# A change to a kernel

A Trainium2 kernel in raw Bass. Each change is traced through the code before it is run; then its result is given, and at the end why.

## The inputs

From the reference program:

~~~python
D_MODEL = 2048
BATCH = 1
SEQ = 256
DEPTH = 1
PLE_DIM = 256
A_HEADS = 16
A_KV_GROUPS = 4
A_REP = A_HEADS // A_KV_GROUPS
HEAD_DIM = 64
A_WIDTH = A_HEADS * HEAD_DIM
A_KV_WIDTH = A_KV_GROUPS * HEAD_DIM
CMP_LEN = 32
CMP_STRIDE = 16
CMP_RATIO = CMP_LEN // CMP_STRIDE
SEL_BLOCK = 64
SEL_TOP_N = 16
WINDOW = 512
Q_BLOCK = 128
FORCE_BONUS = 1000.0
B_WIDTH = D_MODEL // 2
B_GROUPS = 8
B_GROUP_DIM = B_WIDTH // B_GROUPS
B_CHUNK = 128
N_BRANCHES = 2
NEG = -1e30
EPS = 1e-6
IN_SPLITS = [A_WIDTH,
             6 * A_KV_WIDTH,
             3 * A_HEADS,
             A_WIDTH,
             2 * B_WIDTH,
             B_WIDTH,
             N_BRANCHES * D_MODEL]
IN_WIDTH = int(sum(IN_SPLITS))
SPLIT_IDX = [int(c) for c in np.cumsum(IN_SPLITS)[:-1]]
DEPTH_2 = 2
N_META = 16
GRID_W = 64
EPS_2 = 1e-5
N_EVEN = (DEPTH_2 + 1) // 2
N_ODD = DEPTH_2 // 2
SSD_HEAD_DIM = 64
SSD_WIDTH = D_MODEL
SSD_HEADS = SSD_WIDTH // SSD_HEAD_DIM
SSD_GROUPS = 8
SSD_STATE = 128
def setup_inputs(seed=0):
    out = dict(first_inputs(seed))
    for name, value in second_inputs(seed + 1).items():
        if name != "x":
            out[name + "_2"] = value
    return out
def setup_inputs(seed=0):
    import zlib
    import numpy as np
    out = dict(_drawn_inputs(seed))
    spreads = {}
    factors = {'cmp_pe_k': 8.0,
     'cmp_w1_k': 3.673,
     'cmp_w2_k': 3.627,
     'cmp_pe_v': 5.703,
     'ln_v_g': 7.526,
     'ln_v_b': 8.0,
     'sgu_b': 4.974,
     'e_norm_g_2': 3.155,
     'e_conv_b_2': 3.18,
     'e_ssd_norm_g_2': 4.87,
     'e_dw_b_2': 7.323,
     'e_ln_g_2': 8.0,
     'e_ln_b_2': 8.0,
     'o_norm_g_2': 8.0,
     'o_rpb_2': 8.0,
     'final_norm_g_2': 22.166,
     'e_D_2': 37.911}
    for name, (base, spread) in spreads.items():
        noise = np.random.default_rng([zlib.crc32(name.encode()), seed]).standard_normal(out[name].shape)
        drawn = base * np.exp(spread * noise) if base else spread * noise
        out[name] = __import__('jax').numpy.asarray(drawn.astype(out[name].dtype))
    for name, factor in factors.items():
        out[name] = (out[name] * factor).astype(out[name].dtype)
    return out
~~~

## The kernel

This version passes the check below. Parts that the changes do not touch are left out, as marked.

~~~python
from contextlib import ExitStack
import concourse.bass as bass
from concourse import mybir
F = mybir.dt.float32
R = mybir.dt.float32r
ALU = mybir.AluOpType
ACT = mybir.ActivationFunctionType
AX = mybir.AxisListType
ds = bass.ds
P = 128
D = 2048
DT = D // P
S1 = 256
META = 16
T2 = S1 + META
# ... lines 16 to 18 left out
HEADS, GROUPS = 16, 4
# ... lines 20 to 23 left out
BW = 1024
BG = 8
EPS1 = 1e-6
SH, SG, SN = 32, 8, 128
K5, K31 = 5, 31
EPS2 = 1e-5
# ... lines 30 to 40 left out
(R_NORM, R_FINAL, R_ENORM, R_SSD, R_ONORM, R_FNORM, R_LNG, R_LNB, R_DWB, R_LNV) = range(10)
R_DW = 10
R_CW = R_DW + K31
R_CB = R_CW + 2 * K5
R_META = R_CB + 2
NROW = R_META + META
CH = 2048
# ... lines 48 to 57 left out
        self.name, self.its, self.chunks, self.pairs, self.c0, self.p0 = name, its, chunks, pairs, c0, p0
        self.end = c0 + chunks
        self.ppi = pairs // its if its else pairs
ST = {}
_c = _p = 0
for _n, _i, _k, _q in _STREAMS:
    ST[_n] = Stream(_n, _i, _k, _q, _c, _p)
    _c += _k
    _p += _q
CHUNKS = _c
# ... lines 68 to 74 stand in the diff
for _n, _k in _SPLITS:
    SPL[_n] = (_g, _k)
    _g += _k
LO_ENGINE = {"gg": "pool", "xs": "pool", "bc": "pool", "z2": "pool"}
# ... lines 79 to 91 left out
    def do(self, ins):
        ins.then_inc(self.sem, 1)
        self.n += 1
    def sync(self, back=0):
        self.eng.wait_ge(self.sem, self.n - back)
def build(nc, A, out):
    with ExitStack() as ctx:
# ... lines 99 to 101 left out
        def S(name):
            if name not in sems:
                sems[name] = ctx.enter_context(nc.semaphore(name))
            return sems[name]
        raw = [sb(f"raw{i}", [P, CH]) for i in range(RING)]
        whi = [sb(f"whi{i}", [P, CH], R) for i in range(2)]
        wlo = [sb(f"wlo{i}", [P, CH], R) for i in range(2)]
        MH = sb("op_hi", [P, DT, T2], R)
        ML = sb("op_lo", [P, DT, T2], R)
        RES = sb("residual", [P, DT, T2])
        PC = sb("param_cols", [P, DT, NROW])
        ident = sb("ident", [P, P])
        ones = sb("ones", [P, P])
        triF = sb("tri_f", [P, P])
        triB = sb("tri_b", [P, P])
        rstd = sb("rstd", [P, T2])
        ms = sb("ms", [P, T2])
        slopes = sb("slopes", [P, HEADS])
        nslopes = sb("nslopes", [P, HEADS])
# ... lines 121 to 125 left out
        ps = ctx.enter_context(nc.psum_tensor("ps", [P, 8, 512], F))
        def ar(off, *dims):
            n = 1
            for d in dims:
                n *= d
            assert off + n <= AN, (off, dims)
            v = arena[:, off:off + n]
            if len(dims) == 1:
                return v
            names = "abcd"[:len(dims)]
            kw = {names[i]: dims[i] for i in range(len(dims))}
            return v.rearrange(f"p ({' '.join(names)}) -> p {' '.join(names)}", **kw)
        SQX = ar(16724, 2, 4, T2)
# ... lines 139 to 165 left out
        ZA = ar(13440, 8, S1)
        UV = ar(15488, 16, S1)
        Vv = ar(17536, 8, S1)
        ZB = ar(7168, 8, S1)
# ... lines 170 to 175 left out
        GA = ar(2048, 16, S1)
        GB = ar(9216, 16, S1)
        PLEb = ar(15488, 16, S1)
# ... lines 179 to 184 stand in the diff
        XS = ar(4352, DT, T2)
        ZB2 = ar(8704, DT, T2)
# ... lines 187 to 200 left out
        dtN = sb("dt_nat", [P, 3, 2 * SH])
        cN = sb("cum_nat", [P, 3, 2 * SH])
        sp = [ar(15240 + 192 * i, 3, 2 * SH) for i in range(6)]
        aN = ar(15240 + 192 * 6, 3, 2 * SH)
        alog = ar(15240 + 192 * 7, 2 * SH)
        dtb = ar(15240 + 192 * 7 + 64, 2 * SH)
        CF = ar(13056 + 4352, 2, T2)
        TMP = ar(16724, 2, 2, T2)
        CS = ar(20080, T2)
        SQZ = ar(17812, 3, 2, T2)
        YRS = ar(19444, T2)
# ... lines 212 to 249 left out
        hi_ready, half_done = S("hi_ready"), S("half_done")
        lo_sem = {"dve": S("lo_dve"), "pool": S("lo_pool")}
        acc_free = S("acc_free")
        src_ready, mh_ready, ml_ready = S("src_ready"), S("mh_ready"), S("ml_ready")
# ... lines 254 to 261 left out
        def lo_wait(eng, c, n):
            who, count = LO[2 * c + n]
            eng.wait_ge(lo_sem[who], count)
# ... lines 265 to 321 left out
        def multiply(pe, s, i, n, NT, off=0, tile0=0, need=None):
# ... lines 323 to 328 left out
            lo_wait(pe, c, n)
            for k in range(8):
                t = tile0 + 8 * (i % cpp) + k
                if need is not None and n == 0 and j == 0:
                    g0, groups = SPL[need]
                    per = 8 * cpp // groups
                    if (t - tile0) % per == 0:
                        pe.wait_ge(ml_ready, g0 + (t - tile0) // per + 1)
                wh = hi8[c % 2][:, k, n * P:(n + 1) * P]
                wl = lo8[c % 2][:, k, n * P:(n + 1) * P]
                xh, xl = MH[:, t, off:off + NT], ML[:, t, off:off + NT]
                o = ps[:, b + n, 0:NT]
                nc.tensor.matmul(o, wh, xh, start=(i % cpp == 0 and k == 0), stop=False)
                nc.tensor.matmul(o, wh, xl, start=False, stop=False)
                mm = nc.tensor.matmul(o, wl, xh, start=False, stop=(i % cpp == cpp - 1 and k == 7))
            mm.then_inc(half_done, 1)
        def stream_pe(pe, name, NT=S1, off=0, tile0=0, need=None, lo=0, hi=None):
            s = ST[name]
# ... lines 347 to 352 stand in the diff
            pe.wait_ge(acc_free, s.p0 - 1)
            for h in range(2):
                lo_wait(pe, c, h)
            wh = whi[c % 2][:, 0:DT * n].rearrange("p (t n) -> p t n", t=DT)
            wl = wlo[c % 2][:, 0:DT * n].rearrange("p (t n) -> p t n", t=DT)
            for i, (tok, m) in enumerate(toks):
                o = ps[0:m, 2 * (s.p0 % 2), n * i:n * i + n]
                for t in range(DT):
                    xh, xl = MH[:, t, tok:tok + m], ML[:, t, tok:tok + m]
                    nc.tensor.matmul(o, xh, wh[:, t, :], start=(t == 0), stop=False)
                    nc.tensor.matmul(o, xl, wh[:, t, :], start=False, stop=False)
                    mm = nc.tensor.matmul(o, xh, wl[:, t, :], start=False, stop=(t == DT - 1))
            mm.then_inc(half_done, 2)
        def pairof(par):
            return slice(2 * par, 2 * par + 2)
        def split_op_act(act, name, src, hi, per, free_at=0, only=None):
            g0, n = SPL[name]
            if free_at:
                act.wait_ge(half_done, 2 * free_at)
            for g in range(n) if only is None else [only]:
                act.wait_ge(src_ready, g0 + g + 1)
                nc.scalar.activation(hi(g), src(g), ACT.Copy).then_inc(mh_ready, 1)
        def split_op_dve(dve, name, src, hi, lo, g):
            g0, n = SPL[name]
            dve.wait_ge(mh_ready, g0 + g + 1)
            nc.vector.tensor_tensor(lo(g), src(g), hi(g).bitcast(F), ALU.subtract).then_inc(ml_ready, 1)
        def op(t, NT, n=4, tile0=0, off=0):
# ... lines 380 to 386 stand in the diff
                if by_group is not None:
                    act.wait_ge(by_group, g + 1)
                if e or g >= 2:
                    act.wait_ge(norm_sqfree, 4 * e + g - 1)
                nc.scalar.activation(SQX[:, g % 2, :, 0:NT], src(g), ACT.Square).then_inc(norm_sq, 1)
            act.wait_ge(norm_ms, e + 1)
            nc.scalar.activation(rstd[:, 0:NT], ms[:, 0:NT], ACT.Sqrt).then_inc(norm_rt, 1)
        def norm_pe(pe, name, NT, bank=4):
            e = NORM[name]
            for g in range(4):
                pe.wait_ge(norm_half, 4 * e + g + 1)
                for t in range(2):
                    mm = nc.tensor.matmul(ps[:, bank, 0:NT], ones[:, :], SQX[:, g % 2, t, 0:NT],
                                          start=(g == 0 and t == 0), stop=(g == 3 and t == 1))
                mm.then_inc(norm_sqfree, 1)
        def norm_dve(dve, v, name, NT, eps, bank=4, width=D):
            e = NORM[name]
            for g in range(4):
                dve.wait_ge(norm_sq, 4 * e + g + 1)
                nc.vector.tensor_tensor(SQX[:, g % 2, 0:2, 0:NT], SQX[:, g % 2, 0:2, 0:NT], SQX[:, g % 2, 2:4, 0:NT],
                                        ALU.add).then_inc(norm_half, 1)
            dve.wait_ge(norm_sqfree, 4 * e + 4)
            nc.vector.tensor_scalar(ms[:, 0:NT], ps[:, bank, 0:NT], 1.0 / width, eps, ALU.mult,
                                    ALU.add).then_inc(norm_ms, 1)
            dve.wait_ge(norm_rt, e + 1)
            v.do(nc.vector.reciprocal(rstd[:, 0:NT], rstd[:, 0:NT]))
            v.sync()
        def apply_dve(dve, v, name, src, row, NT, off=0, dst=None):
            g0, _ = SPL[name]
            at = (lambda g: SQX[:, g % 2, :, 0:NT]) if dst is None else dst
            for g in range(5):
                if g < 4:
                    if g >= 2 and dst is None:
                        dve.wait_ge(ml_ready, g0 + g - 1)
                    for t in range(4):
                        ins = nc.vector.scalar_tensor_tensor(
                            out=at(g)[:, t, :], in0=src(g)[:, t, :], scalar=PC[:, 4 * g + t, row:row + 1],
                            in1=rstd[:, 0:NT], op0=ALU.mult, op1=ALU.mult)
                    ins.then_inc(src_ready, 1)
                if g >= 1:
                    split_op_dve(dve, name, at, op(MH, NT), op(ML, NT), g - 1)
        sq_done, sq_used, sq_total = S("sq_done"), S("sq_used"), S("sq_total")
        def hi_scaled(act, name, src, row, g, free_at):
            g0, _ = SPL[name]
# ... lines 431 to 436 left out
        def lo_scaled(dve, name, src, row, g):
            g0, _ = SPL[name]
            dve.wait_ge(mh_ready, g0 + g + 1)
            for t in range(4 * g, 4 * g + 4):
                x = src(t)
                NT = x.shape[-1]
# ... lines 443 to 461 left out
        def _(sp_eng):
# ... lines 463 to 535 left out
        def _(pool):
            g = Steps(pool, S("pool_step"))
            def side(name):
                stream_side(pool, "pool", name)
# ... lines 540 to 545 left out
            g.do(nc.gpsimd.memset(ones[:, :], 1.0))
            g.sync()
            diag(ident, ALU.is_equal, 1)
            diag(triF, ALU.is_ge, 1)
            diag(triB, ALU.is_ge, -1)
# ... lines 551 to 558 stand in the diff
                g.sync()
                pool.sem_inc(S("w1_zeroed"), 1)
# ... lines 561 to 567 left out
            pool.wait_ge(ml_ready, sum(SPL["h1"]))
# ... lines 569 to 633 left out
        def _(act):
            a = Steps(act, S("act_step"))
            def side(name, evac=None, **kw):
                stream_side(act, "act", name, evac, **kw)
# ... lines 638 to 642 left out
            def copy_to(dst, fn, NT, scale=1.0):
                def evac(j, par):
                    nc.scalar.activation(tiles(dst, j), ps[:, pairof(par), 0:NT], fn,
                                         scale=scale).then_inc(acc_free, 1)
                return evac
            def via_tmp(fn, name, NT):
                def evac(j, par):
                    if TMPC[name] + j >= 2:
                        act.wait_ge(S("tmp_used"), TMPC[name] + j - 1)
                    nc.scalar.activation(TMP[:, par, :, 0:NT], ps[:, pairof(par), 0:NT], fn).then_inc(acc_free, 1)
                return evac
# ... lines 654 to 704 left out
            def zuz_to(j):
                t = 2 * j
                dst = ZA[:, t:t + 2] if t < 8 else UV[:, t - 8:t - 6] if t < 24 else ZB[:, t - 24:t - 22]
# ... lines 708 to 736 left out
            for m in range(mg.chunks):
# ... lines 738 to 741 left out
                if m % 2 == 1:
                    j = m // 2
                    pair_wait(act, mg, j)
                    dst = GA[:, 2 * j:2 * j + 2] if j < 8 else GB[:, 2 * j - 16:2 * j - 14]
                    nc.scalar.activation(dst, ps[:, pairof((mg.p0 + j) % 2), 0:S1],
                                         ACT.Copy if j < 8 else ACT.Sigmoid).then_inc(acc_free, 1)
# ... lines 748 to 753 left out
                if m == 3:
                    nc.scalar.activation(ZB, ZB, ACT.Silu).then_inc(S("zb_silu"), 1)
# ... lines 756 to 763 stand in the diff
                if m == 9:
                    for i in range(4):
                        act.wait_ge(S("vn_psum"), i + 1)
                        nc.scalar.activation(VN[:, i // 2, 4 * (i % 2):4 * (i % 2) + 4, :],
                                             ps[:, 4 + i, :].rearrange("p (a n) -> p a n", a=4), ACT.Copy).then_inc(S("vn_ready"), 1)
                if m == 17:
                    act.wait_ge(acc_free, mg.p0 + 8)
                    nc.scalar.activation(GA, GA, ACT.Sigmoid).then_inc(S("ga_sig"), 1)
            split_op_act(act, "p", lambda gg: pT, lambda gg: PH, 1, ST["merge"].end)
            s = ST["ple"]
            for i in range(2):
                for j in range(4 * i, 4 * i + 4):
                    act.wait_ge(S("ple_psum"), j + 1)
                    nc.scalar.activation(PLEb[:, 2 * j:2 * j + 2, :], ps[:, pairof((s.p0 + j) % 2), 0:S1], ACT.Copy).then_inc(acc_free, 1)
# ... lines 778 to 790 left out
            def x1_early(i):
                if i == 15:
                    for gq in range(2):
                        split_op_act(act, "x1", op(RES, S1, off=META), op(MH, S1), 4, ST["out1"].end - 1, only=gq)
            side("out1", pre=x1_early)
            for gq in range(2, 4):
# ... lines 797 to 819 stand in the diff
                x = XS[:, 2 * j:2 * j + 2, :]
                nc.scalar.activation(x, x, ACT.Silu).then_inc(S("xbc_ready"), 1)
# ... lines 822 to 828 left out
            def zb2_to(G):
                def evac(par):
                    dst = ZB2.rearrange("p (h i) n -> p i h n", h=2)[:, ds(G + 0, 1)].rearrange("p a h n -> p (a h) n")
                    nc.scalar.activation(dst, ps[:, pairof(par), 0:T2], ACT.Copy).then_inc(acc_free, 1)
                return evac
            for it in range(SG // 2):
                for gg in range(2):
# ... lines 836 to 838 left out
                    nc.scalar.activation(XST, XS[:, ds(G * 2 + 0, 2), :], ACT.Copy).then_inc(S("staged"), 1)
# ... lines 840 to 878 left out
                nc.scalar.dma_start(bias_dram[:, :, row, :], bass.AP(tab_dram.tensor, row * P + GRID - 1,
                                                                     [[7 * P, SH], [-1, GRID], [1, GRID]])).then_inc(S("bias_stored"), 16)
# ... lines 881 to 888 stand in the diff
                        act.wait_ge(norm_sqfree, 4 * cf + g - 1)
                        nc.scalar.activation(SQX[:, g % 2, :, :], op(GU, T2)(g), ACT.Square).then_inc(norm_sq, 1)
                if i == 5:
                    act.wait_ge(norm_ms, cf + 1)
                    nc.scalar.activation(rstd[:, :], ms[:, :], ACT.Sqrt).then_inc(norm_rt, 1)
# ... lines 894 to 921 left out
            def vo_copies(tq):
                for kt in range(3):
                    i = 3 * tq + kt
                    act.wait_ge(S("vo_psum"), i + 1)
                    n = P if kt < 2 else META
                    nc.scalar.activation(VO[0:n, kt, 512 * tq:512 * tq + 512], ps[0:n, 4 + i % 4, :],
# ... lines 928 to 935 stand in the diff
            kq, z3 = ST["kq"], ST["z3"]
            def soft_exp(U):
# ... lines 938 to 943 left out
            def pt_copies(U):
# ... lines 945 to 947 left out
                nc.scalar.activation(PT2[0:META], ps[0:META, 7, 0:S1].rearrange("p (e n) -> p e n", e=2), ACT.Copy).then_inc(S("n_pt"), 1)
# ... lines 949 to 978 left out
        def _(dve):
            v = Steps(dve, S("dve_step"))
            V = nc.vector
            def side(name, evac=None, **kw):
                stream_side(dve, "dve", name, evac, **kw)
# ... lines 984 to 986 left out
            def tl(j, base=0):
                return slice(base + 2 * j, base + 2 * j + 2)
            v.do(V.memset(small[:, :], 0.0))
            v.sync()
            for n in ("n_acc", "rows_used"):
                dve.sem_inc(S(n), SEED)
            halves(dve, "dve", 0)
            halves(dve, "dve", 1)
            for i in range(8):
                dve.wait_ge(S("xT_psum"), i + 1)
                V.tensor_copy(RES[:, 2 * i:2 * i + 2, META:T2],
                              ps[:, 4 + i % 4, :].rearrange("p (a n) -> p a n", a=2)).then_inc(S("xT_copied"), 1)
            for i in range(4):
                dve.wait_ge(S("pc_psum"), i + 1)
# ... lines 1001 to 1007 stand in the diff
                dve.wait_ge(S(f"w1_landed_{'kv'[j]}"), 96)
# ... lines 1009 to 1111 left out
            for m in range(mg.chunks):
                halves(dve, "dve", mg.c0 + m + 2)
                if m == 1:
                    for i in range(2):
                        dve.wait_ge(S("wst_psum"), i + 1)
                        V.tensor_tensor(WST[:, 4 * i:4 * i + 4, :], ps[:, 6 + i, :].rearrange("p (a n) -> p a n", a=4),
                                        triF[:, :].unsqueeze(1).to_broadcast([P, 4, P]), ALU.mult).then_inc(S("wst_ready"), 1)
                if m == 2:
                    dve.wait_ge(S("v_sum"), 1)
                    v.do(V.tensor_scalar(ms[:, 0:S1], ps[:, 4, 0:S1], 1.0 / BW, None, ALU.mult))
                    v.sync()
# ... lines 1123 to 1131 stand in the diff
                    for t in range(8):
                        v.do(V.scalar_tensor_tensor(out=Vv[:, t, :], in0=Vv[:, t, :], scalar=PC[:, t, R_LNV:R_LNV + 1],
                                                    in1=rstd[:, 0:S1], op0=ALU.mult, op1=ALU.mult))
# ... lines 1135 to 1138 left out
                if m == 8:
                    v.sync()
                    for t in range(8):
                        V.tensor_scalar(Vv[:, t, :], Vv[:, t, :], PC[:, 8 + t, R_LNV:R_LNV + 1], None, ALU.add).then_inc(S("v_normed"), 1)
# ... lines 1143 to 1192 left out
            def add_res(NT, off=0, name=None):
                def evac(j, par):
                    r = RES[:, tl(j), off:off + NT]
                    ins = V.tensor_tensor(r, r, ps[:, pairof(par), 0:NT], ALU.add).then_inc(acc_free, 1)
                return evac
            def out1(j, par):
                add_res(S1, META)(j, par)
                if j % 2 == 1:
                    dve.wait_ge(acc_free, ST["out1"].p0 + j + 1)
                    dve.sem_inc(src_ready, 1)
# ... lines 1203 to 1208 left out
            side("out1", out1, pre=x1_early)
            for gq in range(2, 4):
                x1_lo(gq)
            def ple_add(j, par):
                t = tl(j)
# ... lines 1214 to 1233 stand in the diff
                    dve.wait_ge(acc_free, s.p0 + j + 1)
                    d = dst[:, tl(j), 0:NT]
# ... lines 1236 to 1254 stand in the diff
                    if d == 0 and i:
                        V.memset(TRI[:, 0, i, 0:P * i], 0.0)
# ... lines 1257 to 1285 stand in the diff
                mid = K31 // 2
                def w(tap):
                    return PC[:, tile, R_DW + tap:R_DW + tap + 1]
# ... lines 1289 to 1296 left out
                for n in range(cuts[part], cuts[part + 1]):
                    d = taps[n] - mid
                    lo, hi = max(0, -d), T2 - max(0, d)
# ... lines 1300 to 1302 left out
                if part == 3:
                    v.sync()
                    v.do(V.scalar_tensor_tensor(out=x, in0=x, scalar=w(mid), in1=acc[0], op0=ALU.mult, op1=ALU.add))
                    v.sync()
                    v.do(V.scalar_tensor_tensor(out=x, in0=acc[1], scalar=PC[:, tile, R_DWB:R_DWB + 1], in1=x, op0=ALU.add, op1=ALU.add))
                    v.sync()
# ... lines 1309 to 1321 stand in the diff
                V.tensor_copy(CF[0:SH, d, :], ps[0:SH, 4 + d, 0:T2]).then_inc(S("cum_rows_ready"), 1)
            def conv5(name, half):
                def evac(j, par):
                    def col(k, c):
                        return PC[:, 2 * j + k, c:c + 1]
# ... lines 1327 to 1330 left out
                    for tap in (0, 1, 3, 4):
                        d = tap - 2
                        lo, hi = max(0, -d), T2 - max(0, d)
# ... lines 1334 to 1343 left out
            side("xs", conv5("xs", 0), extra=conv_tile(4))
# ... lines 1345 to 1418 left out
            def z2_times(j, par):
                times(XS, "z2", T2)(j, par)
                if j % 2 == 1:
                    dve.wait_ge(S("tmp_used"), TMPC["z2"] + j + 1)
                    dve.sem_inc(src_ready, 1)
# ... lines 1424 to 1433 left out
            ya_lo(3)
            v.sync()
# ... lines 1436 to 1443 stand in the diff
                V.tensor_tensor(YT, ps[:, pairof(par), 0:T2], YRS.unsqueeze(1).to_broadcast([P, 2, T2]), ALU.mult).then_inc(acc_free, 1)
                dve.wait_ge(acc_free, ST["oa"].p0 + j + 1)
                r = RES[:, tl(j), 0:T2]
                v.do(V.tensor_tensor(r, r, YT, ALU.add))
                v.sync()
            cf = NORM["cf"]
            def cf_half(g):
                dve.wait_ge(norm_sq, 4 * cf + g + 1)
                V.tensor_tensor(SQX[:, g % 2, 0:2, :], SQX[:, g % 2, 0:2, :], SQX[:, g % 2, 2:4, :],
                                ALU.add).then_inc(norm_half, 1)
# ... lines 1454 to 1498 left out
            def ob_add(j, par):
                add_res(T2)(j, par)
                if j % 2 == 1:
                    dve.wait_ge(acc_free, ST["ob"].p0 + j + 1)
                    dve.sem_inc(src_ready, 1)
# ... lines 1504 to 1509 left out
            side("ob", ob_add, pre=ob_pre)
# ... lines 1511 to 1513 left out
            h3_lo(3)
# ... lines 1515 to 1522 stand in the diff
                V.scalar_tensor_tensor(out=dst[:, tl(j), 0:NT], in0=ps[:, pairof(p % 2), 0:NT], scalar=by,
                                       in1=rstd[:, off:off + NT].unsqueeze(1).to_broadcast([P, 2, NT]),
                                       op0=ALU.mult, op1=ALU.mult).then_inc(acc_free, 1)
            def v_evac(j, par):
# ... lines 1527 to 1605 left out
        def _(pe):
            T = nc.tensor
# ... lines 1608 to 1769 left out
            for i in range(2):
                c = s.c0 + i
                wh = whi[c % 2][:, :].rearrange("p (t n) -> p t n", t=2)
                wl = wlo[c % 2][:, :].rearrange("p (t n) -> p t n", t=2)
                for j in range(4):
                    pr = 4 * i + j
                    pe.wait_ge(acc_free, s.p0 + pr - 1)
                    if j % 2 == 0:
                        lo_wait(pe, c, j // 2)
                    for n in range(2):
                        o = ps[:, 2 * ((s.p0 + pr) % 2) + n, 0:S1]
                        cc = slice((2 * j + n) * P, (2 * j + n + 1) * P)
                        for k in range(2):
                            T.matmul(o, wh[:, k, cc], PH[:, k, :], start=(k == 0), stop=False)
                            T.matmul(o, wh[:, k, cc], PL[:, k, :], start=False, stop=False)
                            mm = T.matmul(o, wl[:, k, cc], PH[:, k, :], start=False, stop=(k == 1))
                    mm.then_inc(S("ple_psum"), 1)
                    if j % 2 == 1:
                        pe.wait_ge(S("ple_psum"), pr + 1)
                        pe.sem_inc(half_done, 1)
# ... lines 1790 to 1808 stand in the diff
                    n = P if i < 2 else META
                    mm = T.transpose(ps[0:n, 4, 64 * i + SH * d:64 * i + SH * d + SH], CF[0:SH, d, P * i:P * i + n], ident[0:SH, 0:SH])
            mm.then_inc(S("cn_psum"), 1)
            stream_pe(pe, "bc", NT=T2)
# ... lines 1813 to 1845 left out
            cf = NORM["cf"]
# ... lines 1847 to 1952 left out
~~~

## The check

Each version is built for the chip and then run in the instruction-level simulator with its race detector on. The run must end, and the outputs must be finite and agree with the reference within bounds. A version can fail by a data race, a semaphore race, a deadlock, NaN or inf, wrong values, a read of memory that it has not written, or a refusal by the build. The simulator fills memory that was never written with NaN and refuses most reads of bytes that still belong to an earlier tile. The race detector takes semaphore waits and drains, with what follows from them, as order. Queue order serves between TensorE's matmuls and transposes, except in the row-tile case below; on another engine it does not order a compute instruction's write after an earlier compute instruction's read, whatever the distance. It also counts as data races, when nothing orders them, two engines on one PSUM bank and 32-partition quadrant, reads included; two matmuls from different row tiles of one tiling mode into one bank and quadrant; and two Pool instructions in which different Q7 cores both read or both write the same 16 partitions, the cores being counted from each operand's start partition. A wait on an engine's compute instruction covers its earlier compute instructions. Most reads of SBUF or PSUM bytes last written under another tensor's name are refused, padding included.

## Change 1, to the kernel above

~~~diff
--- before.py
+++ after.py
@@ -68,7 +68,7 @@
 STREAM_OF = [n for n, _, k, _ in _STREAMS for _j in range(k)]
 NATURAL = {"gate": 48, "dt": 64}
 KIND = [n if n in NATURAL or n == "ple" else "" for n in STREAM_OF]
-_SPLITS = [("h1", 4), ("p", 1), ("oa1", 4), ("ob1", 4), ("merged", 4), ("x1", 4), ("h2", 4), ("ya", 4),
+_SPLITS = [("h1", 4), ("p", 1), ("oa1", 4), ("ob1", 4), ("merged", 4), ("x1", 4), ("h2", 4), ("h2s", 4), ("ya", 4),
            ("yb", 4), ("h3", 4), ("o3", 4)]
 SPL = {}
 _g = 0
@@ -179,6 +179,12 @@
         G2 = ar(0, 16, S1)
         pnat = ar(0, 2, PLE)
         pT = ar(512, 2, S1)
+        SQP = ar(9216, 3, 2, 2, S1)
+        MEG = ar(14688, DT, META)
+        SQM = ar(14944, DT, META)
+        FEG = ar(20336, DT)
+        H2S = ar(8704, DT, T2)
+        DTF = ar(4352, T2)
         PH, PL = MH[:, 8:10, 0:S1], ML[:, 8:10, 0:S1]
         GU = ar(0, DT, T2)
         XBC = ar(4352, 32, T2)
@@ -347,6 +353,21 @@
             for i in range(lo, s.chunks if hi is None else hi):
                 for n in range(2):
                     multiply(pe, s, i, n, NT, off, tile0, need)
+        def narrow(pe, name, n, NT):
+            s = ST[name]
+            c = s.c0
+            pe.wait_ge(acc_free, s.p0 - 1)
+            for h in range(2):
+                lo_wait(pe, c, h)
+            wh = whi[c % 2][:, 0:DT * n].rearrange("p (t n) -> p t n", t=DT)
+            wl = wlo[c % 2][:, 0:DT * n].rearrange("p (t n) -> p t n", t=DT)
+            o = ps[0:n, 2 * (s.p0 % 2), 0:NT]
+            for t in range(DT):
+                xh, xl = MH[:, t, 0:NT], ML[:, t, 0:NT]
+                nc.tensor.matmul(o, wh[:, t, :], xh, start=(t == 0), stop=False)
+                nc.tensor.matmul(o, wh[:, t, :], xl, start=False, stop=False)
+                mm = nc.tensor.matmul(o, wl[:, t, :], xh, start=False, stop=(t == DT - 1))
+            mm.then_inc(half_done, 2)
         def natural(pe, name, toks, n):
             s = ST[name]
             c = s.c0
@@ -380,7 +401,7 @@
             return lambda g: t[:, tile0 + n * g:tile0 + n * (g + 1), off:off + NT]
         norm_sq, norm_sqfree = S("norm_sq"), S("norm_sqfree")
         norm_half, norm_ms, norm_rt = S("norm_half"), S("norm_ms"), S("norm_rt")
-        NORM = {n: i for i, n in enumerate(["h1", "fin1", "h2", "cf", "fin2"])}
+        NORM = {n: i for i, n in enumerate(["h1", "cf", "fin2"])}
         def norm_act(act, name, src, NT, by_group=None):
             e = NORM[name]
             for g in range(4):
@@ -551,8 +572,7 @@
             for h in range(HEADS):
                 sl = 2.0 ** (-8.0 * (h + 1) / HEADS)
                 nc.gpsimd.memset(slopes[:, h:h + 1], sl)
-                ins = nc.gpsimd.memset(nslopes[:, h:h + 1], -sl)
-            ins.then_inc(S("slopes_ready"), 1)
+                nc.gpsimd.memset(nslopes[:, h:h + 1], -sl)
             def zero_w1(j):
                 g.do(nc.gpsimd.memset(W1[j], 0.0))
                 g.do(nc.gpsimd.memset(W2[j], 0.0))
@@ -756,8 +776,8 @@
                     act.wait_ge(S("v_centred"), 1)
                     nc.scalar.activation(SQv, Vv, ACT.Square).then_inc(S("v_sq"), 1)
                 if m == 5:
-                    act.wait_ge(S("v_ms"), 1)
-                    nc.scalar.activation(rstd[:, 0:S1], ms[:, 0:S1], ACT.Sqrt).then_inc(S("v_rt"), 1)
+                    act.wait_ge(S("factor_ms"), 1)
+                    nc.scalar.activation(rstd[:, 0:S1], ms[:, 0:S1], ACT.Sqrt).then_inc(S("factor_rt"), 1)
                 if m == 6:
                     act.wait_ge(S("wst_psum"), 2)
                     nc.scalar.dma_start(pnat, A["p"][0, 0].rearrange("(t p) n -> p t n", p=P)).then_inc(S("p_landed"), 16)
@@ -797,23 +817,69 @@
                 split_op_act(act, "x1", op(RES, S1, off=META), op(MH, S1), 4, ST["out1"].end, only=gq)
             def pgate(j, par):
                 nc.scalar.activation(tiles(G2, j), ps[:, pairof(par), 0:S1], ACT.Sigmoid).then_inc(acc_free, 1)
-            side("pgate", pgate)
-            act.wait_ge(S("x2_ready"), 1)
-            norm_act(act, "fin1", op(RES, S1, off=META), S1)
-            act.wait_ge(S("block2_in"), 1)
+            def x2_squares(j):
+                act.wait_ge(S("x2_done"), j + 1)
+                if j >= 3:
+                    act.wait_ge(S("x2_summed"), j - 2)
+                slot = 0 if j == 0 else 1 + j % 2
+                nc.scalar.activation(SQP[:, slot, 0], RES[:, 2 * j:2 * j + 2, META:T2], ACT.Square)
+                for k in range(2):
+                    t = 2 * j + k
+                    ins = nc.scalar.activation(SQP[:, slot, 1, k], RES[:, t, META:T2], ACT.Square, scale=PC[:, t, R_FINAL:R_FINAL + 1])
+                ins.then_inc(S("x2_squared"), 1)
+            def h2_hi(gq, free_at):
+                g0, _ = SPL["h2"]
+                act.wait_ge(half_done, 2 * free_at)
+                act.wait_ge(S("gains_ready"), 1)
+                act.wait_ge(src_ready, g0 + gq + 1)
+                nc.scalar.activation(MH[:, 4 * gq:4 * gq + 4, 0:META], MEG[:, 4 * gq:4 * gq + 4], ACT.Copy)
+                for t in range(4 * gq, 4 * gq + 4):
+                    ins = nc.scalar.activation(MH[:, t, META:T2], RES[:, t, META:T2], ACT.Copy, scale=FEG[:, t:t + 1])
+                ins.then_inc(mh_ready, 1)
+            def pgate_pre(i):
+                if i == 1:
+                    nc.scalar.activation(SQM, RES[:, :, 0:META], ACT.Square).then_inc(S("x2_squared"), 1)
+                if i % 2 == 0 and i >= 4:
+                    x2_squares(i // 2 - 2)
+                if i == 15:
+                    h2_hi(0, ST["pgate"].end - 1)
+                    h2_hi(1, ST["pgate"].end - 1)
+            side("pgate", pgate, pre=pgate_pre)
+            x2_squares(6)
+            x2_squares(7)
+            h2_hi(2, ST["pgate"].end)
+            h2_hi(3, ST["pgate"].end)
+            act.wait_ge(S("x2_done"), 8)
             nc.scalar.dma_start(dtb, bass.AP(A["e_dt_bias_2"].tensor, 0, [[0, P], [1, 2 * SH]])).then_inc(S("dt_params"), 16)
             nc.scalar.dma_start(alog, bass.AP(A["e_A_log_2"].tensor, 0, [[0, P], [1, 2 * SH]])).then_inc(S("dt_params"), 16)
-            norm_act(act, "h2", op(RES, T2), T2, S("block2_in"))
-            split_op_act(act, "h2", lambda gg: SQX[:, gg % 2], op(MH, T2), 4, ST["pgate"].end)
-            side("gv", copy_to(GU, ACT.Copy, T2))
+            def r12_roots(i):
+                if i == 0:
+                    act.wait_ge(S("factor_ms"), 2)
+                    nc.scalar.activation(rstd[:, :], rstd[:, :], ACT.Sqrt, scale=1.0 / D)
+                    nc.scalar.activation(ms[:, META:T2], ms[:, META:T2], ACT.Sqrt).then_inc(S("factor_rt"), 1)
+            side("gv", extra=r12_roots)
             one("dt")
-            act.wait_ge(S("dtr_ready"), 1)
-            act.wait_ge(S("dt_params"), 32)
-            nc.scalar.activation(sp[1], sp[0], ACT.Abs).then_inc(S("sp_abs"), 1)
-            act.wait_ge(S("sp_abs"), 1)
-            nc.scalar.activation(sp[1], sp[1], ACT.Exp, scale=-1.0).then_inc(S("sp_exp"), 1)
-            nc.scalar.activation(alog, alog, ACT.Exp).then_inc(S("sp_exp"), 1)
-            side("gg", via_tmp(ACT.Sigmoid, "gg", T2))
+            def gg_sigmoid(i):
+                if i == 1:
+                    softplus_exp()
+                if i % 2 == 1:
+                    act.wait_ge(acc_free, ST["gg"].p0 + i // 2 + 1)
+                    t_ = TMP[:, (ST["gg"].p0 + i // 2) % 2]
+                    nc.scalar.activation(t_, t_, ACT.Sigmoid).then_inc(S("gg_sig"), 1)
+            def softplus_exp():
+                act.wait_ge(S("dtr_ready"), 1)
+                act.wait_ge(S("dt_params"), 32)
+                nc.scalar.activation(sp[1], sp[0], ACT.Abs).then_inc(S("sp_abs"), 1)
+                act.wait_ge(S("sp_abs"), 1)
+                nc.scalar.activation(sp[1], sp[1], ACT.Exp, scale=-1.0).then_inc(S("sp_exp"), 1)
+                nc.scalar.activation(alog, alog, ACT.Exp).then_inc(S("sp_exp"), 1)
+            def h2s_early(i):
+                if i == 15:
+                    for gq in range(2):
+                        split_op_act(act, "h2s", op(H2S, T2), op(MH, T2), 4, ST["gg"].end - 1, only=gq)
+            side("gg", pre=h2s_early, extra=gg_sigmoid)
+            for gq in range(2, 4):
+                split_op_act(act, "h2s", op(H2S, T2), op(MH, T2), 4, ST["gg"].end, only=gq)
             side("xs")
             act.wait_ge(acc_free, ST["bc"].p0)
             def silu_xs(j, par):
@@ -881,8 +947,8 @@
             cf = NORM["cf"]
             def cf_steps(i):
                 if i == 0:
-                    act.wait_ge(S("ya_ms"), 1)
-                    nc.scalar.activation(YRS, YRS, ACT.Sqrt).then_inc(S("ya_rt"), 1)
+                    act.wait_ge(S("factor_ms"), 3)
+                    nc.scalar.activation(YRS, YRS, ACT.Sqrt).then_inc(S("factor_rt"), 1)
                 if i in (1, 3):
                     for g in (i - 1, i):
                         act.wait_ge(S("cf_centred"), g + 1)
@@ -928,8 +994,8 @@
                                          ACT.Copy).then_inc(S("vo_ready"), 1)
             def v_extra(i):
                 if i == 0:
-                    act.wait_ge(S("h3_ms"), 1)
-                    nc.scalar.activation(rstd[:, :], ms[:, :], ACT.Sqrt).then_inc(S("h3_rt"), 1)
+                    act.wait_ge(S("factor_ms"), 4)
+                    nc.scalar.activation(rstd[:, :], ms[:, :], ACT.Sqrt).then_inc(S("factor_rt"), 1)
                 if i in (4, 8, 12):
                     vo_copies(i // 4 - 1)
             side("v", extra=v_extra)
@@ -1001,7 +1067,7 @@
                 V.tensor_copy(PC[:, 4 * i:4 * i + 4, :],
                               ps[:, 4 + i, 0:4 * NROW].rearrange("p (a n) -> p a n", a=4)).then_inc(S("pc_ready"), 1)
             dve.wait_ge(S("pc_ready"), 4)
-            V.tensor_copy(RES[:, :, 0:META], PC[:, :, R_META:NROW]).then_inc(S("meta_ready"), 1)
+            V.tensor_copy(RES[:, :, 0:META], PC[:, :, R_META:NROW])
             norm_dve(dve, v, "h1", S1, EPS1)
             apply_dve(dve, v, "h1", op(RES, S1, off=META), R_NORM, S1)
             def blocks(j):
@@ -1123,9 +1189,9 @@
                     V.tensor_tensor(Vv, Vv, ms[:, 0:S1].unsqueeze(1).to_broadcast([P, 8, S1]), ALU.subtract).then_inc(S("v_centred"), 1)
                 if m == 4:
                     dve.wait_ge(S("v_var"), 1)
-                    V.tensor_scalar(ms[:, 0:S1], ps[:, 5, 0:S1], 1.0 / BW, EPS1, ALU.mult, ALU.add).then_inc(S("v_ms"), 1)
+                    V.tensor_scalar(ms[:, 0:S1], ps[:, 5, 0:S1], 1.0 / BW, EPS1, ALU.mult, ALU.add).then_inc(S("factor_ms"), 1)
                 if m == 5:
-                    dve.wait_ge(S("v_rt"), 1)
+                    dve.wait_ge(S("factor_rt"), 1)
                     v.do(V.reciprocal(rstd[:, 0:S1], rstd[:, 0:S1]))
                 if m == 6:
                     v.sync()
@@ -1214,20 +1280,75 @@
                 dve.wait_ge(acc_free, ST["pgate"].p0 + j + 1)
                 v.do(V.tensor_tensor(PLEb[:, t, :], PLEb[:, t, :], G2[:, t, :], ALU.mult))
                 v.sync()
-                v.do(V.tensor_tensor(RES[:, t, META:T2], RES[:, t, META:T2], PLEb[:, t, :], ALU.add))
-            side("pgate", ple_add)
+                V.tensor_tensor(RES[:, t, META:T2], RES[:, t, META:T2], PLEb[:, t, :], ALU.add).then_inc(S("x2_done"), 1)
+                if j % 2 == 1:
+                    dve.wait_ge(S("x2_done"), j + 1)
+                    dve.sem_inc(src_ready, 1)
+            def x2_sum(j):
+                dve.wait_ge(S("x2_squared"), j + 2)
+                if j >= 2:
+                    dve.wait_ge(S("x2_summed"), j - 1)
+                V.tensor_tensor(SQP[:, 0], SQP[:, 0], SQP[:, 1 + j % 2], ALU.add).then_inc(S("x2_summed"), 1)
+            def h2_lo(gq):
+                g0, _ = SPL["h2"]
+                dve.wait_ge(mh_ready, g0 + gq + 1)
+                V.tensor_tensor(ML[:, 4 * gq:4 * gq + 4, 0:META], MEG[:, 4 * gq:4 * gq + 4], MH[:, 4 * gq:4 * gq + 4, 0:META].bitcast(F), ALU.subtract)
+                for t in range(4 * gq, 4 * gq + 4):
+                    ins = V.scalar_tensor_tensor(out=ML[:, t, META:T2], in0=RES[:, t, META:T2], scalar=FEG[:, t:t + 1],
+                                                 in1=MH[:, t, META:T2].bitcast(F), op0=ALU.mult, op1=ALU.subtract)
+                ins.then_inc(ml_ready, 1)
+            def pgate_pre(i):
+                if i == 1:
+                    V.tensor_tensor(MEG, RES[:, :, 0:META], PC[:, :, R_ENORM:R_ENORM + 1].to_broadcast([P, DT, META]), ALU.mult)
+                    V.tensor_tensor(FEG, PC[:, :, R_FINAL:R_FINAL + 1].rearrange("p t a -> p (t a)"),
+                                    PC[:, :, R_ENORM:R_ENORM + 1].rearrange("p t a -> p (t a)"), ALU.mult).then_inc(S("gains_ready"), 1)
+                    dve.wait_ge(S("gains_ready"), 1)
+                if i == 5:
+                    dve.wait_ge(S("x2_sums"), 1)
+                    v.do(V.tensor_reduce(rstd[:, 0:META], ps[:, 5, 0:DT * META].rearrange("p (t c) -> p c t", t=DT), AX.X, ALU.add))
+                    v.sync()
+                    v.do(V.tensor_scalar(rstd[:, 0:META], rstd[:, 0:META], D * EPS2, None, ALU.add))
+                if i % 2 == 1 and i >= 7:
+                    x2_sum(i // 2 - 2)
+                if i == 15:
+                    h2_lo(0)
+                    h2_lo(1)
+            side("pgate", ple_add, pre=pgate_pre)
+            x2_sum(6)
+            x2_sum(7)
+            h2_lo(2)
+            h2_lo(3)
             v.sync()
-            dve.sem_inc(S("x2_ready"), 1)
-            norm_dve(dve, v, "fin1", S1, EPS1)
-            for t in range(DT):
-                ins = V.scalar_tensor_tensor(out=RES[:, t, META:T2], in0=RES[:, t, META:T2], scalar=PC[:, t, R_FINAL:R_FINAL + 1],
-                                             in1=rstd[:, 0:S1], op0=ALU.mult, op1=ALU.mult)
-                if t % 4 == 3:
-                    ins.then_inc(S("block2_in"), 1)
-            dve.wait_ge(S("block2_in"), 4)
-            norm_dve(dve, v, "h2", T2, EPS2)
-            apply_dve(dve, v, "h2", op(RES, T2), R_ENORM, T2)
-            side("gv")
+            def r12(i):
+                dve.wait_ge(S("x2_sums"), 2)
+                v.do(V.tensor_scalar(ms[:, META:T2], ps[:, 4, 0:S1], 1.0 / D, EPS1, ALU.mult, ALU.add))
+                v.sync()
+                V.scalar_tensor_tensor(out=rstd[:, META:T2], in0=ms[:, META:T2], scalar=D * EPS2, in1=ps[:, 4, S1:2 * S1],
+                                       op0=ALU.mult, op1=ALU.add).then_inc(S("factor_ms"), 1)
+                dve.wait_ge(S("factor_rt"), 2)
+                v.do(V.reciprocal(rstd[:, :], rstd[:, :]))
+                v.do(V.reciprocal(ms[:, META:T2], ms[:, META:T2]))
+                v.sync()
+            def by_r12(dst, j, par):
+                return V.tensor_tensor(dst, ps[:, pairof(par), 0:T2], rstd[:, :].unsqueeze(1).to_broadcast([P, 2, T2]), ALU.mult).then_inc(acc_free, 1)
+            def gv_evac(j, par):
+                by_r12(GU[:, tl(j), :], j, par)
+            def gv_extra(i):
+                if i == 0:
+                    r12(i)
+                if i == 2:
+                    V.tensor_tensor(H2S[:, :, 0:META], MEG, rstd[:, 0:META].unsqueeze(1).to_broadcast([P, DT, META]), ALU.mult)
+                if 3 <= i < 11:
+                    for t in (2 * i - 6, 2 * i - 5):
+                        ins = V.scalar_tensor_tensor(out=H2S[:, t, META:T2], in0=RES[:, t, META:T2], scalar=FEG[:, t:t + 1], in1=rstd[:, META:T2],
+                                                     op0=ALU.mult, op1=ALU.mult)
+                    if i % 2 == 0:
+                        ins.then_inc(src_ready, 1)
+                if 8 <= i < 16:
+                    for t in (2 * i - 16, 2 * i - 15):
+                        v.do(V.scalar_tensor_tensor(out=RES[:, t, META:T2], in0=RES[:, t, META:T2], scalar=PC[:, t, R_FINAL:R_FINAL + 1],
+                                                    in1=ms[:, META:T2], op0=ALU.mult, op1=ALU.mult))
+            side("gv", gv_evac, extra=gv_extra)
             def times(dst, name, NT, per=2, base=0):
                 s = ST[name]
                 def evac(j, par):
@@ -1236,19 +1357,11 @@
                     V.tensor_tensor(d, d, TMP[:, par, :, 0:NT], ALU.mult).then_inc(S("tmp_used"), 1)
                 return evac
             one("dt")
+            dve.wait_ge(half_done, 2 * ST["dt"].end)
+            V.tensor_tensor(DTF[0:2 * SH], ps[0:2 * SH, 2 * (ST["dt"].p0 % 2), 0:T2], rstd[0:2 * SH, :], ALU.mult).then_inc(acc_free, 1)
             v.do(V.memset(sp[0], 0.0))
             v.do(V.memset(TRI, 1.0))
-            dve.wait_ge(S("dt_params"), 32)
-            dve.wait_ge(half_done, 2 * ST["dt"].end)
-            dve.wait_ge(acc_free, ST["dt"].p0)
             v.sync()
-            b = 2 * (ST["dt"].p0 % 2)
-            v.do(V.tensor_tensor(sp[0][:, 0:2, :], ps[:, b, 0:128].rearrange("p (a n) -> p a n", a=2),
-                                 dtb.unsqueeze(1).to_broadcast([P, 2, 2 * SH]), ALU.add))
-            v.do(V.tensor_tensor(sp[0][0:META, 2, :], ps[0:META, b, 128:192], dtb[0:META], ALU.add))
-            v.sync()
-            dve.sem_inc(acc_free, 1)
-            dve.sem_inc(S("dtr_ready"), 1)
             for i in range(3):
                 for d, tri in enumerate((triF, triB)):
                     n = P if i < 2 else META
@@ -1257,29 +1370,38 @@
                     if d == 1 and i < 2:
                         V.memset(TRI[:, 1, i, P * i + P:T2], 0.0)
                     v.do(V.tensor_copy(TRI[:, d, i, P * i:P * i + n], tri[:, 0:n]))
-            dve.wait_ge(S("sp_exp"), 2)
-            v.do(V.tensor_scalar(sp[2], sp[1], 2.0, None, ALU.add))
-            v.sync()
-            v.do(V.reciprocal(sp[2], sp[2]))
-            v.sync()
-            v.do(V.tensor_tensor(sp[2], sp[1], sp[2], ALU.mult))
-            v.sync()
-            v.do(V.tensor_tensor(sp[3], sp[2], sp[2], ALU.mult))
-            v.sync()
-            v.do(V.tensor_scalar(sp[4], sp[3], 1.0 / 19, None, ALU.mult))
-            for k in range(8, 0, -1):
+            def dt_bias():
+                dve.wait_ge(S("dt_params"), 32)
+                dve.wait_ge(S("dt_psum"), 1)
+                v.do(V.tensor_tensor(sp[0][:, 0:2, :], ps[:, 4, 0:128].rearrange("p (a n) -> p a n", a=2),
+                                     dtb.unsqueeze(1).to_broadcast([P, 2, 2 * SH]), ALU.add))
+                v.do(V.tensor_tensor(sp[0][0:META, 2, :], ps[0:META, 4, 128:192], dtb[0:META], ALU.add))
                 v.sync()
-                v.do(V.scalar_tensor_tensor(out=sp[4], in0=sp[4], scalar=1.0 / (2 * k + 1), in1=sp[3], op0=ALU.add, op1=ALU.mult))
-            v.sync()
-            v.do(V.scalar_tensor_tensor(out=sp[4], in0=sp[4], scalar=1.0, in1=sp[2], op0=ALU.add, op1=ALU.mult))
-            v.do(V.tensor_scalar(sp[5], sp[0], 0.0, None, ALU.max))
-            v.sync()
-            v.do(V.scalar_tensor_tensor(out=dtN[:, :, :], in0=sp[4], scalar=2.0, in1=sp[5], op0=ALU.mult, op1=ALU.add))
-            v.sync()
-            v.do(V.scalar_tensor_tensor(out=aN, in0=dtN[:, :, :], scalar=-1.0, in1=alog.unsqueeze(1).to_broadcast([P, 3, 2 * SH]),
-                                        op0=ALU.mult, op1=ALU.mult))
-            v.sync()
-            dve.sem_inc(S("a_nat_ready"), 1)
+                dve.sem_inc(S("dtr_ready"), 1)
+            def softplus():
+                dve.wait_ge(S("sp_exp"), 2)
+                v.do(V.tensor_scalar(sp[2], sp[1], 2.0, None, ALU.add))
+                v.sync()
+                v.do(V.reciprocal(sp[2], sp[2]))
+                v.sync()
+                v.do(V.tensor_tensor(sp[2], sp[1], sp[2], ALU.mult))
+                v.sync()
+                v.do(V.tensor_tensor(sp[3], sp[2], sp[2], ALU.mult))
+                v.sync()
+                v.do(V.tensor_scalar(sp[4], sp[3], 1.0 / 19, None, ALU.mult))
+                for k in range(8, 0, -1):
+                    v.sync()
+                    v.do(V.scalar_tensor_tensor(out=sp[4], in0=sp[4], scalar=1.0 / (2 * k + 1), in1=sp[3], op0=ALU.add, op1=ALU.mult))
+                v.sync()
+                v.do(V.scalar_tensor_tensor(out=sp[4], in0=sp[4], scalar=1.0, in1=sp[2], op0=ALU.add, op1=ALU.mult))
+                v.do(V.tensor_scalar(sp[5], sp[0], 0.0, None, ALU.max))
+                v.sync()
+                v.do(V.scalar_tensor_tensor(out=dtN[:, :, :], in0=sp[4], scalar=2.0, in1=sp[5], op0=ALU.mult, op1=ALU.add))
+                v.sync()
+                v.do(V.scalar_tensor_tensor(out=aN, in0=dtN[:, :, :], scalar=-1.0, in1=alog.unsqueeze(1).to_broadcast([P, 3, 2 * SH]),
+                                            op0=ALU.mult, op1=ALU.mult))
+                v.sync()
+                dve.sem_inc(S("a_nat_ready"), 1)
             def conv31(tile, part):
                 x = GU[:, tile, :]
                 acc = [ps[:, 6, 0:T2], ps[:, 7, 0:T2]]
@@ -1309,13 +1431,34 @@
                     v.do(V.tensor_tensor(CSUM[:, :], CSUM[:, :], x, ALU.add))
             def conv_tile(base):
                 return lambda i: conv31(base + i // 4, i % 4)
+            def gg_scale(j, par):
+                by_r12(TMP[:, par], j, par)
+            def gg_times(j):
+                dve.wait_ge(S("gg_sig"), j + 1)
+                d = GU[:, tl(j), :]
+                V.tensor_tensor(d, d, TMP[:, (ST["gg"].p0 + j) % 2], ALU.mult).then_inc(S("tmp_used"), 1)
             def conv_gg(i):
-                for k in {0: ()}.get(i, (i - 1,)) + ((15,) if i == 15 else ()):
+                if i % 2 == 0 and i >= 2:
+                    gg_times(i // 2 - 1)
+                if i == 0:
+                    dt_bias()
+                if i == 1:
+                    softplus()
+                for k in {0: (), 1: (), 14: (12, 13), 15: (14, 15)}.get(i, (i - 2,)):
                     if k % 4 == 0:
                         dve.wait_ge(S("tmp_used"), TMPC["gg"] + k // 8 + 1)
                     conv31(k // 4, k % 4)
+            def h2s_lo(gq):
+                split_op_dve(dve, "h2s", op(H2S, T2), op(MH, T2), op(ML, T2), gq)
+            def h2s_early(i):
+                if i == 15:
+                    h2s_lo(0)
+                    h2s_lo(1)
             v.do(V.memset(CSUM[:, :], 0.0))
-            side("gg", times(GU, "gg", T2), extra=conv_gg)
+            side("gg", gg_scale, extra=conv_gg, pre=h2s_early)
+            h2s_lo(2)
+            h2s_lo(3)
+            gg_times(7)
             dve.wait_ge(S("tmp_used"), TMPC["gg"] + 8)
             for d in range(2):
                 dve.wait_ge(S("cum_psum"), d + 1)
@@ -1436,8 +1579,8 @@
             dve.sem_inc(S("conv31_done"), 1)
             def ya_scale():
                 dve.wait_ge(sq_total, 1)
-                V.tensor_scalar(YRS, ps[:, 4, 0:T2], 1.0 / D, EPS2, ALU.mult, ALU.add).then_inc(S("ya_ms"), 1)
-                dve.wait_ge(S("ya_rt"), 1)
+                V.tensor_scalar(YRS, ps[:, 4, 0:T2], 1.0 / D, EPS2, ALU.mult, ALU.add).then_inc(S("factor_ms"), 1)
+                dve.wait_ge(S("factor_rt"), 3)
                 v.do(V.reciprocal(YRS, YRS))
                 v.sync()
             def oa_add(j, par):
@@ -1515,8 +1658,8 @@
             def odd_scale(i):
                 if i == 0:
                     dve.wait_ge(sq_total, 2)
-                    V.tensor_scalar(ms[:, :], ps[:, 4, 0:T2], 1.0 / D, EPS2, ALU.mult, ALU.add).then_inc(S("h3_ms"), 1)
-                    dve.wait_ge(S("h3_rt"), 1)
+                    V.tensor_scalar(ms[:, :], ps[:, 4, 0:T2], 1.0 / D, EPS2, ALU.mult, ALU.add).then_inc(S("factor_ms"), 1)
+                    dve.wait_ge(S("factor_rt"), 4)
                     v.do(V.reciprocal(rstd[:, :], rstd[:, :]))
                     v.sync()
             def scaled(dst, j, p, off, NT, by=1.0):
@@ -1790,19 +1933,31 @@
             stream_pe(pe, "upa", need="oa1")
             stream_pe(pe, "upb", tile0=8, need="ob1")
             stream_pe(pe, "out1", need="merged")
-            stream_pe(pe, "pgate", need="x1")
-            norm_pe(pe, "fin1", S1)
-            norm_pe(pe, "h2", T2)
-            stream_pe(pe, "gv", NT=T2, need="h2")
-            natural(pe, "dt", [(0, P), (P, P), (2 * P, META)], 2 * SH)
-            stream_pe(pe, "gg", NT=T2)
+            stream_pe(pe, "pgate", need="x1", hi=3)
+            pe.wait_ge(S("x2_squared"), 1)
+            T.matmul(ps[:, 5, 0:DT * META], ones[:, :], SQM.rearrange("p t c -> p (t c)"), start=True, stop=True).then_inc(S("x2_sums"), 1)
+            stream_pe(pe, "pgate", lo=3)
+            stream_pe(pe, "gv", NT=T2, need="h2", hi=1)
+            pe.wait_ge(S("x2_summed"), 7)
+            for k in range(2):
+                mm = T.matmul(ps[:, 4, :].rearrange("p (a n) -> p a n", a=2), ones[:, :], SQP[:, 0, :, k, :], start=(k == 0), stop=(k == 1))
+            mm.then_inc(S("x2_sums"), 1)
+            stream_pe(pe, "gv", NT=T2, need="h2", lo=1)
+            narrow(pe, "dt", 2 * SH, T2)
+            stream_pe(pe, "gg", NT=T2, hi=1)
+            pe.wait_ge(acc_free, ST["gg"].p0)
+            for i in range(3):
+                n = P if i < 2 else META
+                mm = T.transpose(ps[0:n, 4, 64 * i:64 * i + 64], DTF[0:2 * SH, P * i:P * i + n], ident[0:2 * SH, 0:2 * SH])
+            mm.then_inc(S("dt_psum"), 1)
+            stream_pe(pe, "gg", NT=T2, lo=1)
             pe.wait_ge(S("a_nat_ready"), 1)
             for d in range(2):
                 for i in range(3):
                     n = P if i < 2 else META
                     mm = T.matmul(ps[0:SH, 4 + d, 0:T2], aN[0:n, i, SH * d:SH * d + SH], TRI[0:n, d, i, :], start=(i == 0), stop=(i == 2))
                 mm.then_inc(S("cum_psum"), 1)
-            stream_pe(pe, "xs", NT=T2)
+            stream_pe(pe, "xs", NT=T2, need="h2s")
             pe.wait_ge(S("cum_rows_ready"), 2)
             for d in range(2):
                 for i in range(3):
~~~

### Trace

1. Hunks in order.
- `_SPLITS`: adds `h2s` (4 groups) after `h2`.
- Arena views: `SQP` 9216..12288, `MEG` 14688..14944, `SQM` 14944..15200, `FEG` 20336..20352, `H2S` 8704..13056, `DTF` 4352..4624.
- `narrow`: output [64, 272], `half_done` += 2.
- `NORM`: h1, cf, fin2 become 0, 1, 2.
- Pool: the `slopes_ready` increment goes.
- `factor_ms`/`factor_rt` replace the pairs for v, ya and h3, and serve the new factor.
- ACT: squares, `h2_hi`, roots, sigmoid in TMP, softplus inside gg, `h2s` splits.
- DVE: `meta_ready` goes; `x2_done`, `x2_sum`, `h2_lo`, `r12`, scaled evacuations, H2S, RES final norm, DTF, `dt_bias`, `softplus`, `gg_times`.
- PE: sums into banks 5 and 4, `narrow`, DTF transposes into bank 4, `need="h2s"`.

2. Split counters. Does h2s line up? For `src_ready`, `ple_add` adds one at j = 1, 3, 5, 7 (4 for h2). `gv_extra` adds at i = 4, 6, 8, 10 (4 for h2s). `h2_hi` and `split_op_act` give 4 + 4 `mh_ready`; `h2_lo` and `h2s_lo` give 4 + 4 `ml_ready`. At i = 4, t = 2, 3 completes tiles 0..3, so group 0 is whole, and its meta columns were written at i = 2. The counts agree.

3. Squares and sums. ACT: meta square at i = 1 (`x2_squared` 1), then `x2_squares(i // 2 - 2)` at i = 4, 6, ..., 14 gives j = 0..5, then 6 and 7. DVE: `x2_sum` at i = 7, 9, ..., 15 gives j = 1..5, then 6 and 7, seven sums. PE waits `x2_summed` 7, which matches. j = 1 waits `x2_squared` 3 (meta, 0, 1). Slot reuse: j = 3 writes slot 2, last used by j = 1, after `x2_summed` 1. j = 7 waits 5, the sum of j = 5. j = 0 alone writes slot 0. Closed by `act.wait_ge(S("x2_summed"), j - 2)`.

4. Is RES ready when squared? `x2_done` j + 1 comes from the add itself. For meta columns, the writer is the early `tensor_copy` without its increment; a later DVE completion that ACT waits on (`norm_half` through `norm_ms`) covers it. Whether an omitted line still waits on `meta_ready`, `slopes_ready`, `x2_ready` or `block2_in` is not printed; every printed waiter is gone.

5. The factor's arithmetic. The PE puts sum x² in bank 4 columns 0..255 and sum (xf)² in 256..511: moving [P, 2, 256], 512 fp32, one bank. `ms` = mean + EPS1; `rstd` = ms·D·EPS2 + sum (xf)²; Sqrt with scale 1/D gives sqrt(sum/D + EPS2·ms), the two norms composed. Meta: sum + D·EPS2, same root. `MEG` carries the e_norm gain, `FEG` the product of both. The values are right. The STT reads one PSUM tensor only.

6. Shared semaphores. `factor_ms`: DVE alone, values 1 (v), 2 (r12), 3 (ya), 4 (h3). `factor_rt`: ACT alone, the same order. In `r12_roots` the increment sits on the second Sqrt and covers the first. The meta part of `rstd`, written at pgate i = 5, precedes the increment on DVE. No race.

7. Overwriting MH early. `h2_hi(0)` and `(1)` at i = 15 wait `half_done` 2·(end − 1), chunks 0..14. The last chunk is odd in its pair, so `8 * (i % cpp)` gives tiles 8..15 and groups 0, 1 are free. The same holds for `h2s_early` with gg. ML writes follow `mh_ready`, hence that wait. Groups 2 and 3 wait for the full end.

8. Does H2S destroy SQP? H2S's first write is at gv i = 2; `r12` at i = 0 waits `x2_sums` 2, after the PE has read SQP, itself after all DVE sums. Ordered. `MEG` (14688) and `SQM` end at 15200, below sp at 15240. `FEG` ends at 20352, where CS ends, so it fits; its last reads are at gv i = 10, before cumulative work.

9. RES on DVE: H2S reads tile t at i = 3 + t/2, and the final norm overwrites it at i = 8 + t/2. Does anything order write after read? The queue does not. t = 0: read at i = 3, written at i = 8. The evacuation at i = 7 waits for PE chunk 7, whose lo half comes from a later DVE iteration, since the visible convention is `halves(..., c0 + m + 2)` and gv is not in `LO_ENGINE`. That links back to DVE after the read. For t = 14, read at i = 10, written at i = 15, the evacuation at 13 waits on lo work from about i = 11. The body of `stream_side` is left out, so this rests on that convention. ACT's reads of RES in `h2_hi` are covered by `mh_ready`.

10. dt path. `narrow` takes [128, 64] stationary and 272 moving columns into one bank. DVE waits `half_done`, writes DTF, and its `then_inc(acc_free, 1)` follows gv increments by the same engine. PE waits `acc_free` gg.p0, which includes dt, before the transposes. Outputs are [128, 64], [128, 64], [16, 64] at columns 0, 64, 128, which `dt_bias` reads. Bank 4 was last read in `r12`, before DTF. `sp[0]` is zeroed and synced first, so rows above META of block 2 are defined. XS later overwrites DTF after `dt_psum` was waited.

11. Deadlock in gg at the start? PE runs chunk 0, transposes, and signals; DVE's extra 0 sets `dtr_ready`; ACT's extra 1 gives `sp_exp` before it waits for pair 0; DVE's softplus at 1 then runs. gg's lo halves are Pool's. At i = 15 ACT has finished sigmoid 6 at i = 13, and DVE's `gg_times(6)` at 14 needs `gg_sig` 7. `gg_times(7)` follows both `h2s_lo` calls, while ACT produces `gg_sig` 8 before its groups 2, 3. No cycle.

12. TMP reuse on DVE: `gg_scale(j + 2)` overwrites what `gg_times(j)` read. j = 0: read at i = 2, and conv k = 0 waits `tmp_used` TMPC + 1; rewritten at i = 5. j = 1: read at i = 4, conv k = 3 at i = 5 has part 3's `v.sync()`, rewritten at i = 7. j = 2: read at i = 6, where k = 4 waits only for TMPC + 1, rewritten at i = 9; the tap lines of parts 0 to 2 are partly left out, but the following pairs are also linked by ACT: `acc_free` of gg_scale(3) at i = 7 follows the read, yet DVE waits for its `gg_sig` at i = 8, so the read is covered before i = 9. That link holds for every j, including j = 5 (read 12, `gg_sig` 7 waited at 14, write 15).

13. Conv schedule: i = 2..13 gives 0..11, then 12, 13 and 14, 15; all 16. Tile 2 (k = 8) waits TMPC + 2, pair 1. Correct.

14. bc and zb2 overwriting H2S: ACT's reads are covered by `mh_ready`, DVE's by `ml_ready` → PE → `half_done`. cf's norm counts start at 4 after h1, consistent with `NORM["cf"]` = 1.

15. Weighing: no counter, bank, value or order fault in the printed lines. The riskiest new access is the in-place final norm of RES in gv against DVE's own earlier reads, closed by the lo-half chain through `half_done`; TMP reuse is closed by `dve.wait_ge(S("gg_sig"), j + 1)`. Residual risk lies in omitted waiters of removed semaphores and omitted arena views. The forecast is a pass.

Verdict before the run: it passes the check (chance of passing: 77 in 100).

### Result

The version passed the check. It also gave the right result on a Trainium2 chip.

## Why change 1 passed

A near version failed with a data race:

~~~text
RaceCondition: Single-core race (core 0)
READ(op_hi) without proper synchronization with prior op WRITE(op_hi) which is Activation instruction #539, but this READ is only synchronized with Activation instructions through #538.
Prior Instruction I-2524 : ACT Activation wait:S[src_ready]>=24 out=[dt.float32r@op_hi_set+2176:[[4352, 128], [272, 4], [1, 16]]] in=[dt.float32@arena_set+14816:[[20352, 128], [1, 64]], 0, 1, 0] func=ActivationFunctionType.Copy 
[cut]
~~~

From that version to this one:

~~~diff
--- before.py
+++ after.py
@@ -1943,5 +1943,5 @@
                 mm = T.matmul(ps[:, 4, :].rearrange("p (a n) -> p a n", a=2), ones[:, :], SQP[:, 0, :, k, :], start=(k == 0), stop=(k == 1))
             mm.then_inc(S("x2_sums"), 1)
-            stream_pe(pe, "gv", NT=T2, lo=1)
+            stream_pe(pe, "gv", NT=T2, need="h2", lo=1)
             narrow(pe, "dt", 2 * SH, T2)
             stream_pe(pe, "gg", NT=T2, hi=1)
~~~

The easiest place to break is the second gv chunk. Tile groups 0 and 1 are split early, by `h2_hi(0, ...)` and `h2_hi(1, ...)` at i = 15. Groups 2 and 3 are split only after pgate, and gv is now cut in two around the sum matmuls. Under the printed guard, `multiply` waits on `ml_ready` only when `need` is given, so each half needs its own `need="h2"`. The line that keeps it right is `stream_pe(pe, "gv", NT=T2, need="h2", lo=1)`. For t = 8 it waits for `ml_ready` g0 + 3, and `h2_lo(2)` raises that only after `mh_ready` for the group.

The near version lacks only that argument. Its message names an Activation Copy to `op_hi` at offset 2176 = 8 · 272, tile 8, from arena 14816 = 14688 + 8 · 16, which is `MEG` tile 8, waiting `src_ready` 24 = 21 + 3. That is the meta copy of `h2_hi(2)`. The `x2_summed` 7 wait orders the PE after ACT's squares, but not after this copy, which ACT issues next; likely that is the point "through #538". The message does not print the reader; likely it is a chunk 1 matmul at tile 8. The rule, a read synchronized with the prior write, comes from the message.

The trace in hindsight. The forecast was right, but no step tests the risk that the near version shows. Step 7 follows only the overwriting of MH and ML, not the read of groups 2 and 3 by gv chunk 1, and step 1 does not list `need="h2"` on the two gv calls. Step 9 rested on the left-out body of `stream_side`, step 12 on its order of evacuation and extra, and step 4 left open waiters of removed semaphores in left-out lines. The pass settles for the simulator that no such waiter hangs and that the TMP reuse is ordered there; the chip run adds a right result.

To carry over. When a matmul stream that waits for its operand group by group is cut into two calls, check that the later call still carries the wait for the groups its chunks are the first to read, since a wait on other work placed between them need not cover those writes.
